# A change to a kernel

A Trainium2 kernel in raw Bass. Each change is traced through the code before it is run; then its result is given, and at the end why.

## The inputs

From the reference program:

~~~python
D_MODEL = 1024
BATCH = 1
SEQ = 1024
DEPTH = 1
MIX_WIDTH = D_MODEL
HG_HEADS = 4
HG_DK = 128
HG_DV = 128
HG_KEY_WIDTH = HG_HEADS * HG_DK
HG_VAL_WIDTH = HG_HEADS * HG_DV
HG_CHUNK = 64
ATT_HEADS = 8
ATT_KV_HEADS = 2
ATT_GROUP = ATT_HEADS // ATT_KV_HEADS
ATT_HD = 64
ATT_Q_WIDTH = ATT_HEADS * ATT_HD
ATT_KV_WIDTH = ATT_KV_HEADS * ATT_HD
WINDOW = 128
ATT_BLOCK = 128
HG_COLS = 2 * HG_KEY_WIDTH + 2 * HG_VAL_WIDTH
ATT_COLS = ATT_Q_WIDTH + 2 * ATT_KV_WIDTH
IN_COLS = HG_COLS + ATT_COLS
D_FF = 2816
CONV_W = 3
EPS = 1e-6
POOL_WINDOWS = (2, 4, 8, 16)
N_POOL_GROUPS = len(POOL_WINDOWS)
POOL_GROUP_DIM = D_MODEL // 8
POOL_W = N_POOL_GROUPS * POOL_GROUP_DIM
FOX_HEADS = 8
FOX_HEAD_DIM = 64
FOX_W = FOX_HEADS * FOX_HEAD_DIM
Q_BLOCK = 128
OFF_POOL = 0
OFF_Q = OFF_POOL + POOL_W
OFF_K = OFF_Q + FOX_W
OFF_V = OFF_K + FOX_W
OFF_F = OFF_V + FOX_W
OFF_GP = OFF_F + FOX_HEADS
OFF_GF = OFF_GP + D_MODEL
IN_W = OFF_GF + D_MODEL
N_MEM = 256
X_HEADS = 4
def setup_inputs(seed=0):
    out = dict(first_inputs(seed))
    for name, value in second_inputs(seed + 1).items():
        if name != "x":
            out[name + "_2"] = value
    return out
def setup_inputs(seed=0):
    import zlib
    import numpy as np
    out = dict(_drawn_inputs(seed))
    spreads = {}
    factors = {'b_attn': 3.208,
     'hg_norm_w': 4.715,
     'sinks': 8.0,
     'norm_ffn_w': 3.562,
     'conv_b': 4.933,
     'conv_b_2': 8.0}
    for name, (base, spread) in spreads.items():
        noise = np.random.default_rng([zlib.crc32(name.encode()), seed]).standard_normal(out[name].shape)
        drawn = base * np.exp(spread * noise) if base else spread * noise
        out[name] = __import__('jax').numpy.asarray(drawn.astype(out[name].dtype))
    for name, factor in factors.items():
        out[name] = (out[name] * factor).astype(out[name].dtype)
    return out
~~~

## The kernel

This version passes the check below. Parts that the changes do not touch are left out, as marked.

~~~python
from contextlib import ExitStack
import concourse.bass as bass
from concourse import mybir
F32 = mybir.dt.float32
F32R = mybir.dt.float32r
BF16 = mybir.dt.bfloat16
I32 = mybir.dt.int32
U8 = mybir.dt.uint8
ALU = mybir.AluOpType
ACT = mybir.ActivationFunctionType
AX = mybir.AxisListType
P = 128
T = 1024
D = 1024
KT = D // P
# ... lines 16 to 23 left out
HG = 4
# ... lines 25 to 83 left out
        for slot, _ in chunks:
            used[slot] += iters
    return out
def program(nc, a, out):
    segments = weight_segments(a)
    bases = segment_bases(segments)
    def use(name, pos, i):
        slot = segments[name][1][pos][0]
        assert [s for s, _ in segments[name][1]].count(slot) == 1
        return bases[name][slot] + i
# ... lines 94 to 101 left out
    with ExitStack() as ctx:
# ... lines 103 to 113 left out
        UH, UHf = two_names("UH", [P, KT, T])
# ... lines 115 to 142 left out
        def pair(n):
            return PS[:, 2 * n:2 * n + 2, :].rearrange("p b n -> p (b n)")
# ... lines 145 to 152 left out
        zq1 = dram("zq1", (HG * P, T))
        zf1 = dram("zf1", (HG * P, T))
        zg1 = dram("zg1", (HG * P, T))
# ... lines 156 to 169 left out
        w_ready = [sem(f"w_ready{s}") for s in range(3)]
# ... lines 171 to 173 left out
        def release(seg, pos, counter, first, each):
            released[seg, pos] = (counter, first, each)
# ... lines 176 to 226 left out
        class Enter(Stage):
            def setup(self):
# ... lines 229 to 235 left out
                self.hi, self.lo = [c(f"half_hi{h}", KT) for h in range(2)], [c(f"half_lo{h}", KT) for h in range(2)]
# ... lines 237 to 323 left out
            def scaled_tiles(self, pe, h, ks):
                for k in ks:
# ... lines 326 to 328 left out
                    if k >= 4:
                        pe.wait_ge(*self.lo[h](k - 1 if (h, k // 2) == (1, 3) else k - 3))
# ... lines 331 to 351 left out
            def vector(self, dve):
# ... lines 353 to 378 left out
                def low(h):
                    for k in range(KT):
                        dve.wait_ge(*self.hi[h](k + 1))
                        dve.scalar_tensor_tensor(out=UL[:, k, half(h)], in0=PS[:, self.bank(h, k), :], scalar=pc("norm_mix_w", k),
                                                 in1=UH[:, k, half(h)].bitcast(F32), op0=ALU.mult, op1=ALU.subtract).then_inc(self.lo[h].sem, 1)
# ... lines 384 to 411 left out
        class HalfNorm:
            def __init__(self, phases, banks, y=None, residual=None, store=False, on_tensor=(), kept=False):
# ... lines 414 to 424 left out
                self.hi, self.lo = s("hi", KT * split), s("lo", KT * split)
# ... lines 426 to 567 left out
            def low_weighted(self, dve, h, ks):
                for k in ks:
                    dve.wait_ge(*self.hi[h](k + 1))
                    dve.scalar_tensor_tensor(out=UL[:, k, half(h)], in0=XT[:, k, half(h)], scalar=pc(self.phases[-1][1], k),
                                             in1=UH[:, k, half(h)].bitcast(F32), op0=ALU.mult, op1=ALU.subtract).then_inc(self.lo[h].sem, 1)
            def low(self, dve, h, k):
                dve.wait_ge(*self.hi[h](k + 1))
                dve.tensor_tensor(UL[:, k, half(h)], self.weighted_input(h, k), UH[:, k, half(h)].bitcast(F32),
                                  ALU.subtract).then_inc(self.lo[h].sem, 1)
            def split(self, dve, h, ks):
                p = len(self.phases) - 1
                if not ks:
                    return
                for k in ks:
                    if self.kept and k == 0:
                        dve.wait_ge(*self.stored[h](64))
                    if k >= 2:
                        dve.wait_ge(*self.lo[h](k - 1))
                    self.scaled(dve, h, p, k, self.weighted_input(h, k), XT[:, k, half(h)], k, self.u_ready[h])
                    if k >= 1:
                        self.low(dve, h, k - 1)
                if ks[-1] == KT - 1:
                    self.low(dve, h, KT - 1)
        class Join(Stage):
            follows = True
            def __init__(self, name, first, segs, norm):
                self.first, self.segs, self.norm = first, segs, norm
                super().__init__(name)
            def setup(self):
                self.full, self.free = self.count("full", 2 * KT), self.count("free", 2 * KT)
                self.res = [self.count(f"res{h}", 16) for h in range(2)]
                for h, seg in enumerate(self.segs):
                    for pos in range(2):
                        release(seg, pos, self.full, h * KT + 2 * pos + 2, 4)
            def tile(self, pe, n):
                first = self.first
                h, t = n // KT, n % KT
                seg, pos, i, f = self.segs[h], t // 2 % 2, t // 4, t % 2
                slot = segments[seg][1][pos][0]
                if f == 0:
                    pe.wait_ge(w_ready[slot], use(seg, pos, i) + 2)
                if n == 0:
                    pe.wait_ge(*first.lo(1))
                    pe.wait_ge(*first.o_lo(HG - 1))
                if t == 0:
                    pe.wait_ge(*first.wo_lo(16 if h else 12))
                pe.wait_ge(*(self.free(n - 3) if n >= 4 else first.pt_done(16) if n >= 2 else first.mx(16)))
                H, L = weights(slot, KT)
                for k in range(KT):
                    half_tiles(pe, H, L, (f,), k, KT, h, {f: n % 4}, self.full)
                if n == KT + 1:
                    self.norm.add_up(pe, 0, 0)
            def tensor(self, pe):
                for n in range(3, 2 * KT):
                    self.tile(pe, n)
            def scalar(self, act):
                norm = self.norm
                act.wait_ge(*self.first.wo_full(16))
                act.wait_ge(*self.first.lo(1))
                for h in range(2):
                    act.dma_start(XT[:, :, half(h)], xres.rearrange("(k p) t -> p k t", p=P)[:, :, half(h)]).then_inc(self.res[h].sem, 16)
                for n in range(2 * KT):
                    h, t = n // KT, n % KT
                    act.wait_ge(*self.free(n + 1))
                    norm.square(act, h, 0, t, XT[:, t, half(h)])
                    if t % 2:
                        norm.keep_pair(act, h, t // 2)
                    if n == KT + 1:
                        norm.rstd(act, 0, 0)
                    if n >= KT + 2 and t < 6:
                        norm.high(act, 0, (2 * t - 4, 2 * t - 3))
                norm.rstd(act, 1, 0)
            def vector(self, dve):
                norm = self.norm
                for n in range(2 * KT):
# ... lines 643 to 646 left out
                    dve.tensor_tensor(XT[:, t, half(h)], PS[:, n % 4, :], XT[:, t, half(h)], ALU.add).then_inc(self.free.sem, 1)
# ... lines 648 to 652 left out
        class FFN(Stage):
# ... lines 654 to 710 left out
            def tokens_of(self, c, f):
                return pair(2 * (c % 2) + f)
# ... lines 713 to 778 left out
            def head(self, pe):
                for h in range(2):
                    for slot, full in ((0, self.g_full), (1, self.u_full)):
                        if h == 0 and slot < len(self.before):
                            pe.wait_ge(*self.before[slot])
                        if h == 0:
                            pe.wait_ge(w_ready[slot], bases[self.seg + "_head"][slot] + 2)
                        H, L = weights(slot, KT)
                        for k in range(KT):
                            self.norm.beside(pe, h, slot, k)
                            if slot == 0:
                                pe.wait_ge(*self.norm.lo[h](k + 1))
# ... lines 791 to 1007 left out
            def vector(self, dve):
# ... lines 1009 to 1074 left out
                dve.wait_ge(*norm.lo[0](KT))
# ... lines 1076 to 1085 left out
                dve.wait_ge(*norm.lo[1](KT))
# ... lines 1087 to 1170 left out
                dve.wait_ge(*then.lo[0](KT))
# ... lines 1172 to 1181 left out
                dve.wait_ge(*then.lo[1](KT))
# ... lines 1183 to 1188 left out
            def sync(self, sp):
                down = a["w_down_2" if self.second else "w_down"].rearrange("o (k p) n -> p (o k) n", p=P)
                acts = act_rows.rearrange("(k p) t -> p k t", p=P)
                def load_strip(c):
                    if c < 2:
                        sp.wait_ge(w_ready[c], bases[self.seg + "_head"][c] + 2)
# ... lines 1195 to 1298 left out
                        pool.wait_ge(*self.product(2 * self.GROUPS - 1, 4 if slot else 3))
                    else:
                        pool.wait_ge(*self.chunk_done(n - 3))
                    for j in range(5):
                        if j < 4:
                            cols = slice(j * HALF, (j + 1) * HALF)
                            pool.tensor_copy(wh[slot][:, cols], raw[n % 2][:, cols]).then_inc(self.rows_hi.sem, 1)
                        if j:
                            cols = slice((j - 1) * HALF, j * HALF)
                            pool.wait_ge(*self.rows_hi(4 * n + j))
                            ins = pool.tensor_tensor(wl[slot][:, cols], raw[n % 2][:, cols], wh[slot][:, cols].bitcast(F32), ALU.subtract)
                    ins.then_inc(self.rows_ready.sem, 1)
                for c in range(2 * self.GROUPS):
                    units(c)
                for n in range(self.CHUNKS):
                    rows(n)
            def held(self):
                return {self.SLOTS[n % 3]: self.chunk_done(n) for n in range(self.CHUNKS - 3, self.CHUNKS)}
        class First(Stage):
            follows = True
            CHUNKS = (("v", 0, "in1_v_mk", 0), ("mk", 0, "in1_v_mk", 1), ("mk", 1, "mem", 0), ("mv", 0, "mem", 1), ("mv", 1, "mem_g", 0),
                      ("g", 0, "mem_g", 1), ("f", 1, "in1_fq2", 0), ("q", 1, "in1_fq2", 1), ("v", 1, "in1_vg2", 0), ("g", 1, "in1_vg2", 1),
                      ("a", 0, "in1_a_kv", 0), ("kv", 0, "in1_a_kv", 1), ("a", 1, "in1_a2", 0))
            AHEAD = 8
            STEPS = 9
            HEADS_AT = (9, 11, 13)
            def __init__(self, name, enter):
                self.enter = enter
                super().__init__(name)
            @staticmethod
            def parts(what):
                return 1 if what in ("mk", "mv") else 4
            @staticmethod
            def beside(h):
                return range(8) if h < HG - 1 else (0, 1, 2, 3, 5)
            def setup(self):
                c = counter
                n = sum(self.parts(what) for what, _, _, _ in self.CHUNKS)
                self.n = n
                self.h_full, self.h_done = c("project_full", 4), c("project_z_done", 4)
                self.q_full, self.q_done = c("projecttokens_full", n), c("projecttokens_free", n)
                self.zst = [c(f"project_z_stored{j}", 16 * uses) for j, uses in enumerate((2, 2, 11, 10))]
                release("in1_fq", 0, self.h_full, 2, 0)
                release("in1_fq", 1, self.h_full, 4, 0)
                at = 0
                for what, _, seg, pos in self.CHUNKS:
                    at += self.parts(what)
                    release(seg, pos, self.q_full, at, 0)
                self.m_full, self.m_hi, self.m_lo = c("half_acc1", KT), c("half_hi0", KT), c("half_lo0", KT)
                per_head = {"f_loaded": 16, "q_loaded": 16, "v_loaded": 16, "g_loaded": 16, "fk": 2, "scan": 8, "dd": 14, "ex": 7, "mr": 7, "pl": 8, "pr": 8, "e0": 2}
                def s(what):
                    return c("hgrn_" + what, HG * per_head.get(what, 1))
# ... lines 1351 to 1355 left out
                self.sq, self.ss, self.l2, self.r2, self.n1, self.n2, self.hi, self.lo = (
                    s(x) for x in ("sq", "ss", "l2", "r2", "n1", "n2", "hi", "lo"))
# ... lines 1358 to 1370 left out
                self.wV_turned, self.wV_ready, self.o_hi, self.o_lo = c("hgrn_wV_turned", 1), c("hgrn_wV_ready", 1), s("o_hi"), s("o_lo")
                self.s_full, self.m_ready, self.e_done = c("attend_s_full", 16), c("attend_m_ready", 16), c("attend_exp_done", 16)
                self.mx, self.inv, self.p_ready = c("attend_mx", 16), c("attend_inv", 32), c("attend_den", 32)
                self.pt_full, self.pt_done = c("attend_pt_full", 16), c("attend_pt_copied", 16)
                self.wo_full, self.wo_hi, self.wo_lo = c("attend_o_full", 16), c("turnheads_hi", 16), c("turnheads_free", 16)
# ... lines 1376 to 1383 left out
            def first_tiles(self, pe):
                for h in range(2):
                    for pos in range(2):
                        if h == 0:
                            pe.wait_ge(w_ready[pos], use("in1_fq", pos, 0) + 2)
                        H, L = weights(pos, KT)
                        for k in range(KT):
                            if pos == 0:
                                pe.wait_ge(*self.enter.lo[h](max(k + 1, 4) if h else k + 1))
# ... lines 1393 to 1395 left out
            def products(self, pe):
                n = 0
                for what, _, seg, pos in self.CHUNKS:
                    slot = segments[seg][1][pos][0]
                    pe.wait_ge(w_ready[slot], use(seg, pos, 0) + 2)
                    H, L = weights(slot, KT)
                    for part in range(self.parts(what)):
                        pe.wait_ge(*(self.q_done(n - 1) if n >= 2 else self.h_done(1)))
                        bank = PS[:, n % 2, :]
                        tokens, u = (), (UH, UL)
                        if what == "v":
                            tokens = (2 * part, 2 * part + 1)
                        elif what == "mv":
                            tokens, u = (0, 1), UM
                            pe.wait_ge(*self.m_lo(KT))
                        if what == "mk":
                            pe.wait_ge(*self.m_lo(KT))
                            for f in range(2):
                                for k in range(KT):
                                    for j, (w, x) in enumerate(((H, UM[0]), (H, UM[1]), (L, UM[0]))):
                                        mm = pe.matmul(bank[:, f * MEM:(f + 1) * MEM], w[:, k, f * P:(f + 1) * P], x[:, k, :],
                                                       start=(k == 0 and j == 0), stop=(k == KT - 1 and j == 2))
# ... lines 1418 to 1423 stand in the diff
                        for y, t in enumerate(tokens):
                            out = bank[:, y * CH:(y + 1) * CH]
                            for k in range(KT):
                                for j, (w, x) in enumerate(((H, u[0]), (L, u[0]), (H, u[1]))):
                                    mm = pe.matmul(out, x[:, k, t * P:(t + 1) * P], w[:, k, :],
                                                   start=(k == 0 and j == 0), stop=(k == KT - 1 and j == 2))
                        mm.then_inc(self.q_full.sem, 1)
                        n += 1
                        yield
            def memory_tiles(self, pe):
                pe.wait_ge(*self.enter.by_dve(6))
                for k in range(KT):
                    if k in (0, 2, 4):
                        pe.wait_ge(*self.h_done(k // 2 + 2))
                    if k >= 6:
                        pe.wait_ge(*self.m_lo(k - 5))
                    for b in range(2):
                        tr = pe.transpose(self.memory_tile(k)[:, b * P:(b + 1) * P], MN[:, b, k * P:(k + 1) * P], ident[:])
                    tr.then_inc(self.m_full.sem, 1)
            def memory_tile(self, k):
                return PS[:, 2 + k % 6, 0:MEM]
            def sums(self, pe, h):
                pe.wait_ge(*self.sq(h + 1))
                pe.wait_ge(*self.kc(h + 1))
                if h == HG - 1:
                    pe.wait_ge(*self.wV_ready(1))
                for x in range(2):
                    mm = pe.matmul(pair(1)[:, half(x)], ones[:], self.o[:, half(x)], start=True, stop=True)
                mm.then_inc(self.ss.sem, 1)
            def head_step(self, pe, h, p):
                def c(t, n):
                    return t[:, n * P:(n + 1) * P]
                if p == 0:
# ... lines 1457 to 1462 left out
                    for n in range(NBLK):
                        mm = pe.matmul(c(pair(1), n), c(self.k, n), c(self.q, n), start=True, stop=True)
# ... lines 1465 to 1476 left out
                    pe.wait_ge(*self.pr(h * 8 + 1))
                    self.sums(pe, h - 1)
                if p == 3:
                    pe.wait_ge(*self.ke(h + 1))
                    pe.wait_ge(*(self.l2(h) if h else self.pr(1)))
                    for n in range(NBLK):
                        mm = pe.transpose(c(pair(1), n), c(self.KE, n), ident[:])
                    mm.then_inc(self.tk.sem, 1)
                if p == 4:
                    pe.wait_ge(*self.kc(h + 1))
                    pe.wait_ge(*self.v_loaded(h * 16 + 16))
                    if h:
                        pe.wait_ge(*self.n1(h))
                    for n in range(NBLK):
                        mm = pe.matmul(c(pair(3), n), c(self.KET, n), c(self.v, n), start=True, stop=True)
                    mm.then_inc(self.kv.sem, 1)
                if p == 8:
                    pe.wait_ge(*self.pr(h * 8 + 8))
                    pe.wait_ge(*self.st(h * 7 + 7))
                    pe.wait_ge(*self.q0(h + 1))
                    for n in range(NBLK):
                        mm = pe.matmul(c(pair(3), n), c(self.v, n), c(self.ST, n), start=True, stop=n == 0)
# ... lines 1499 to 1507 stand in the diff
                pe.wait_ge(*self.vz_done)
                pe.wait_ge(*self.kc(HG))
                for n in range(NBLK):
                    mm = pe.transpose(pair(1)[:, n * P:(n + 1) * P], self.vz[:, n * P:(n + 1) * P], ident[:])
                mm.then_inc(self.wV_turned.sem, 1)
            def window(self, pe, products):
                def scores(u):
                    g, b = u // 8, u % 8
                    k0, nk = self.window_keys(b)
                    if b == 0:
                        pe.wait_ge(*self.w_loaded[g](64))
                    if u == 0:
                        pe.wait_ge(*self.pr(HG * 8))
                    elif u <= self.SPREAD:
                        pe.wait_ge(*self.mx(u))
                    elif u == self.SPREAD + 1:
                        pe.wait_ge(*self.q_done(self.n))
                    else:
                        pe.wait_ge(*self.mx(u - 1))
                    for i in range(4):
                        r, t = i // 2, i % 2
                        rows = slice(r * 64, (r + 1) * 64)
                        mm = pe.matmul(self.scores_at(u)[:, i * CH:i * CH + nk * P], self.wQ[2 * g + t][rows, b * P:(b + 1) * P],
                                       self.wK[g][rows, k0 * P:(k0 + nk) * P], start=True, stop=True)
                    mm.then_inc(self.s_full.sem, 1)
                def turn(u):
                    k0, nk = self.window_keys(u % 8)
                    pe.wait_ge(*self.p_ready(2 * u + 2))
                    pe.wait_ge(*(self.pt_done(u) if u >= 1 else self.l2(HG)))
                    for j in range(nk):
                        for i in range(4):
                            tr = pe.transpose(PS[:, 2 + j, i * P:(i + 1) * P], self.wP[u % 3][:, i * CH + j * P:i * CH + (j + 1) * P], ident[:])
                    tr.then_inc(self.pt_full.sem, 1)
                def values(u):
                    g, b = u // 8, u % 8
                    k0, nk = self.window_keys(b)
                    pe.wait_ge(*self.pt_done(u + 1))
                    if u == 0:
                        pe.wait_ge(*self.wV_ready(1))
                    pe.wait_ge(*(self.wo_lo(u - 1) if u >= 2 else self.n1(HG)))
                    for r in range(2):
                        for j in range(nk):
                            mm = pe.matmul(PS[r * 64:(r + 1) * 64, 6 + u % 2, 0:CH], self.wV[:, (k0 + j) * P + g * 64:(k0 + j) * P + (g + 1) * 64],
                                           self.wPT[u % 2][j][:, r * CH:(r + 1) * CH], start=j == 0, stop=j == nk - 1)
                    mm.then_inc(self.wo_full.sem, 1)
                for t in range(16 + 3):
                    if t < 16:
                        scores(t)
                    if t == 0:
                        self.sums(pe, HG - 1)
                    if 0 <= t - 2 < 16:
                        turn(t - 2)
                    if 0 <= t - 3 < 16:
                        values(t - 3)
                    if t < self.SPREAD:
                        next(products)
                    if t >= 16:
                        self.then.tile(pe, t - 16)
            def tensor(self, pe):
                self.first_tiles(pe)
                products = self.products(pe)
                for n in range(self.AHEAD):
                    next(products)
                    if n == 1:
                        self.memory_tiles(pe)
                for h in range(HG):
                    for p in range(self.STEPS):
                        self.head_step(pe, h, p)
                        if p in self.beside(h):
                            next(products)
                        if h == HG - 1 and p == 6:
                            self.turn_values(pe)
                self.window(pe, products)
            def scalar(self, act):
                uses, stored = [0] * 4, {}
                battn = PCOL["b_attn"][1]
                def store(j, dst, z, name):
                    act.dma_start(dst, z).then_inc(self.zst[j].sem, 16)
                    uses[j] += 16
                    stored[name] = self.zst[j](uses[j])
                for j, (z, func, scale) in enumerate(((zf1, ACT.Sigmoid, 1.0), (zf1, ACT.Sigmoid, 1.0), (zq1, ACT.Copy, HG_SCALE), (zq1, ACT.Copy, HG_SCALE))):
                    if j == 0:
                        act.wait_ge(*self.enter.stored[0](16))
                    act.wait_ge(*self.h_full(j + 1))
                    act.activation(sc(j * T, T), pair(j), func, scale=scale).then_inc(self.h_done.sem, 1)
                    act.wait_ge(*self.h_done(j + 1))
                    store(j, z[(j % 2) * P:(j % 2 + 1) * P, :], sc(j * T, T), "ffqq"[j] + str(j % 2))
                def evacuations():
                    n, tile = 0, 0
                    for what, i, seg, pos in self.CHUNKS:
                        for part in range(self.parts(what)):
# ... lines 1599 to 1603 left out
                            first = part % 2 == 0
                            if first and uses[j]:
# ... lines 1606 to 1625 left out
                            if what in ("mk", "mv") or not first:
# ... lines 1627 to 1640 left out
                            yield
# ... lines 1642 to 1674 left out
                def squares(h):
# ... lines 1676 to 1678 left out
                    act.activation(self.o, pair(3), ACT.Square).then_inc(self.sq.sem, 1)
                def log_of_sums(h):
                    act.wait_ge(*self.ss(h + 1))
                    act.activation(self.R, pair(1), ACT.Ln, bias=eps, scale=1.0 / P).then_inc(self.l2.sem, 1)
# ... lines 1683 to 1685 left out
                def head_step(h, p):
# ... lines 1687 to 1700 left out
                    if p == 1:
                        decay(1)
                        if h + 1 < HG:
# ... lines 1704 to 1712 left out
                    if p == 4:
                        act.wait_ge(*self.tk(h + 1))
                        act.activation(self.KET, pair(1), ACT.Copy).then_inc(self.kc.sem, 1)
# ... lines 1716 to 1724 left out
                    if p == 7 and h + 1 < HG:
# ... lines 1726 to 1728 left out
                    if h == HG - 1:
                        if p == 6:
                            load_queries(0)
                        if p == 7:
                            act.wait_ge(*self.kv(HG))
                            load_keys(0)
                            load_keys(1)
                        if p == 8:
                            act.wait_ge(*self.mr(HG * LEVELS))
                            act.wait_ge(*self.q0(HG))
                            load_queries(1)
                            act.wait_ge(*self.wV_turned(1))
                            act.activation(self.wV, pair(1), ACT.Copy).then_inc(self.wV_ready.sem, 1)
                def load_queries(t):
                    load(self.wQ[t], aq1[t * P:(t + 1) * P, :], self.w_loaded[t // 2], f"a{t}")
# ... lines 1744 to 1746 left out
                for h in range(HG):
                    for p in range(self.STEPS):
                        head_step(h, p)
                        if p == 8 and h + 1 < HG:
# ... lines 1751 to 1753 left out
                last = HG - 1
# ... lines 1755 to 1764 left out
                def turned(u):
                    n = self.window_keys(u % 8)[1] * HALF
                    act.wait_ge(*self.pt_full(u + 1))
                    if u == 1:
                        act.wait_ge(*self.n1(HG))
                    if u >= 2:
                        act.wait_ge(*self.wo_full(u - 1))
                    act.activation(sc((3 + u % 2) * T, n), pair(1)[:, 0:n], ACT.Copy).then_inc(self.pt_done.sem, 1)
                def high(u):
                    g, b = u // 8, u % 8
                    act.wait_ge(*self.wo_full(u + 1))
                    act.activation(UH[:, 4 + 2 * g:6 + 2 * g, b * P:(b + 1) * P], PS[:, 6 + u % 2, 0:CH].rearrange("p (t n) -> p t n", t=2),
                                   ACT.Copy).then_inc(self.wo_hi.sem, 1)
                for t in range(16 + 4):
                    if 0 <= t - 4 < 16:
                        high(t - 4)
                    if 0 <= t - 2 < 16:
                        turned(t - 2)
                    if t < 16:
                        probs(t)
                    if t in self.HEADS_AT:
                        h = self.HEADS_AT.index(t)
                        act.wait_ge(*self.o_loaded(16))
                        act.activation(UH[:, h, :], ULf[:, h, :], ACT.Copy).then_inc(self.o_hi.sem, 1)
                    if t == 1:
                        root(last)
                    if t == 4:
                        act.wait_ge(*self.n2(HG))
# ... lines 1793 to 1802 stand in the diff
            def columns(self, what, u):
                return sm[:, what * 8 + (u % 2) * 4:what * 8 + (u % 2) * 4 + 4]
            def vector(self, dve):
                for k in range(KT):
                    dve.wait_ge(*self.m_hi(k + 1))
                    dve.scalar_tensor_tensor(out=UM[1][:, k, :], in0=self.memory_tile(k), scalar=pc("mem_g_2", k), in1=UM[0][:, k, :].bitcast(F32),
                                             op0=ALU.mult, op1=ALU.subtract).then_inc(self.m_lo.sem, 1)
                def halves(t, m):
                    v = t.rearrange("p (n h m) -> p n h m", h=2, m=m)
                    return v[:, :, 0, :], v[:, :, 1, :]
                def normed(h):
                    dve.wait_ge(*self.r2(h + 1))
                    dve.scalar_tensor_tensor(out=self.o, in0=pair(3), scalar=pc("hg_norm_w"), in1=self.R,
                                             op0=ALU.mult, op1=ALU.mult).then_inc(self.n1.sem, 1)
                def gated(h):
                    dve.wait_ge(*self.n1(h + 1))
                    dve.wait_ge(*self.g_loaded(h * 16 + 16))
                    dve.tensor_tensor(self.o, self.o, self.g, ALU.mult).then_inc(self.n2.sem, 1)
                def head_step(h, p):
                    def exponents(l):
                        m = 64 >> l
                        b0, b1 = halves(self.b, m)
# ... lines 1825 to 1871 left out
                    if p == 1:
# ... lines 1873 to 1875 left out
                        dve.tensor_tensor(self.ST.rearrange("p (n t) -> p n t", n=NBLK),
                                          pair(1).rearrange("p (n t) -> p n t", n=NBLK),
# ... lines 1878 to 1895 left out
                    if p == 7:
                        dve.wait_ge(*self.kv(h + 1))
                        for n in range(NBLK - 1):
                            s0, s1 = slice(n * P, (n + 1) * P), slice((n + 1) * P, (n + 2) * P)
                            if n == 0:
                                dve.tensor_copy(self.S[:, s1], pair(3)[:, s0]).then_inc(self.st.sem, 1)
                            else:
                                dve.wait_ge(*self.st(h * 7 + n))
                                dve.scalar_tensor_tensor(out=self.S[:, s1], in0=self.S[:, s0], scalar=self.ends[:, n:n + 1],
                                                         in1=pair(3)[:, s0], op0=ALU.mult, op1=ALU.add).then_inc(self.st.sem, 1)
                for h in range(HG):
# ... lines 1907 to 1909 left out
                def maximum(u):
                    g = u // 8
                    nk = self.window_keys(u % 8)[1]
                    mx, nm, es = self.columns(0, u), self.columns(1, u), self.columns(2, u)
# ... lines 1914 to 1916 left out
                    for i in range(4):
                        m = dve.tensor_tensor_reduce(out=self.wP[u % 3][:, i * CH:i * CH + nk * P], in0=self.scores_at(u)[:, i * CH:i * CH + nk * P],
                                                     in1=band[:, (2 - nk) * P:2 * P], scale=1.0, scalar=-3.0e38, op0=ALU.add, op1=ALU.max,
                                                     accum_out=mx[:, i:i + 1])
                    m.then_inc(self.mx.sem, 1)
                    dve.wait_ge(*self.mx(u + 1))
# ... lines 1923 to 1926 left out
                    dve.scalar_tensor_tensor(out=pairs(nm), in0=pairs(mx), scalar=-0.125, in1=by_parity(nsink), op0=ALU.mult, op1=ALU.min)\
# ... lines 1928 to 1942 left out
                def low(u):
# ... lines 1944 to 1946 left out
                    dve.tensor_tensor(t, PS[:, 6 + u % 2, 0:CH].rearrange("p (t n) -> p t n", t=2),
                                      UH[:, 4 + 2 * g:6 + 2 * g, b * P:(b + 1) * P].bitcast(F32), ALU.subtract).then_inc(self.wo_lo.sem, 1)
                last = HG - 1
                for t in range(16 + 4):
# ... lines 1951 to 1958 left out
                    if t == 5:
                        dve.wait_ge(*self.hi(1))
                        dve.tensor_tensor(UL[:, last, :], self.o, UH[:, last, :].bitcast(F32), ALU.subtract).then_inc(self.lo.sem, 1)
                    if 0 <= t - 4 < 16:
                        low(t - 4)
                    if t - 1 in self.HEADS_AT:
                        h = self.HEADS_AT.index(t - 1)
                        dve.wait_ge(*self.o_hi(h + 1))
                        dve.tensor_tensor(UL[:, h, :], ULf[:, h, :], UH[:, h, :].bitcast(F32), ALU.subtract).then_inc(self.o_lo.sem, 1)
        class Second(Stage):
# ... lines 1969 to 1977 left out
            def setup(self):
# ... lines 1979 to 1996 left out
                self.s_full, self.mx, self.m_ready, self.e_done = c("attend_s_full", n), c("attend_mx", n), c("attend_m_ready", n), c("attend_exp_done", n)
# ... lines 1998 to 2006 left out
                self.turned_loaded, self.hi, self.lo = [c(f"second_loaded{j}", 16) for j in range(3)], c("turnheads_hi", 8), c("turnheads_free", 8)
# ... lines 2008 to 2035 left out
            def head(self, pe):
                norm = self.norm
                for h in range(2):
                    for pos in range(2):
                        slot = segments["in2_pool"][1][pos][0]
                        if h == 0:
                            pe.wait_ge(w_ready[slot], use("in2_pool", pos, 0) + 2)
                        H, L = weights(slot, KT)
                        for k in range(KT):
                            if pos == 0:
                                pe.wait_ge(*norm.lo[h](k + 1))
                            half_tiles(pe, H, L, (0, 1), k, KT, h, (4 * pos + h, 4 * pos + 2 + h), self.p_full if h else None)
                            norm.between(pe, h, pos, k)
            def quantum(self, pe, n):
# ... lines 2050 to 2059 left out
                if n == 0 or n >= 2 and part == 0:
                    pe.wait_ge(w_ready[slot], use(seg, pos, 0) + 2)
# ... lines 2062 to 2079 left out
            def mix(self, pe, g):
# ... lines 2081 to 2084 left out
                for h in range(2):
                    mm = pe.matmul(pair(2 + g % 2)[:, half(h)], self.pool_w[:, g * P:(g + 1) * P], sc(2 * T + h * HALF, HALF),
                                   start=True, stop=True)
                mm.then_inc(self.m_full.sem, 1)
            def gate(self, pe, q, ks):
# ... lines 2090 to 2093 left out
                if ks[0] == 0:
                    if q % 4 == 0:
                        pe.wait_ge(w_ready[slot], use(seg, pos, 0) + 2)
# ... lines 2097 to 2100 left out
            def scores(self, pe, u):
# ... lines 2102 to 2105 left out
                if u:
                    pe.wait_ge(*self.mx(u))
                else:
                    pe.wait_ge(*self.q_done(24))
                for r in range(2):
                    pe.matmul(pair(r)[:, b * P:n], identb[:], bmask[:, 1, :], start=True, stop=False, skip_group_check=True)
                for c in range(0, n, HALF):
                    e = min(c + HALF, n)
                    for r in range(2):
                        rows = slice(r * 64, (r + 1) * 64)
                        mm = pe.matmul(pair(r)[:, c:e], self.Q[j % 2][rows, b * P:n], self.K[j % 2][rows, c:e],
# ... lines 2117 to 2143 left out
            def tensor(self, pe):
# ... lines 2145 to 2156 left out
                for t in range(self.UNITS + 2):
                    first, second, third = (0, 4, 4) if t < 27 else {27: (2, 2, 0), 28: (2, 2, 0), 29: (0, 2, 2), 30: (2, 2, 0)}.get(t, (0, 0, 0))
                    if t < self.UNITS:
                        self.scores(pe, t)
                    gates(first)
# ... lines 2162 to 2171 left out
            def scalar(self, act):
                for g in range(4):
                    act.wait_ge(*self.p_full(g + 1))
                    act.activation(self.u[g], pair(g), ACT.Copy).then_inc(self.p_done.sem, 1)
# ... lines 2176 to 2183 left out
                def mixed(g):
# ... lines 2185 to 2187 left out
                    act.activation(self.mixed[g % 2], pair(2 + g % 2), ACT.Copy, scale=pc("pool_scale_2", g)).then_inc(self.m_done.sem, 1)
# ... lines 2189 to 2253 left out
                for t in range(self.UNITS + 2):
# ... lines 2255 to 2275 left out
                    if t % 8 == 1 and t // 8 < 3:
                        if t > 1:
                            act.wait_ge(*self.mx(t - 1))
                        self.load(act, t // 8 + 1)
                    if t == 25:
                        act.wait_ge(*self.mx(24))
# ... lines 2282 to 2298 left out
            def vector(self, dve):
# ... lines 2300 to 2340 left out
                def maximum(u):
                    j, mx = u // 8, self.columns(0, u)
# ... lines 2343 to 2345 left out
                    for r in range(2):
                        p = self.probs(u, r)
                        n = self.blocks(u) * P // 2
                        m = dve.tensor_tensor_reduce(out=p, in0=pair(r)[:, 0:n], in1=self.bias[j % 2][r][:, 0:n], scale=1.0, scalar=-3.0e38,
                                                     op0=ALU.add, op1=ALU.max, accum_out=mx[:, r:r + 1])
                    m.then_inc(self.mx.sem, 1)
                    dve.wait_ge(*self.mx(u + 1))
                    dve.tensor_scalar(self.columns(1, u), mx, -0.125, None, ALU.mult).then_inc(self.m_ready.sem, 1)
# ... lines 2354 to 2362 left out
                for t in range(self.UNITS + 2):
# ... lines 2364 to 2369 left out
                    for g in range(4 if t == self.UNITS else 0):
                        dve.wait_ge(*self.hi(g + 1))
                        dve.tensor_tensor(UL[:, g, :], XTf[:, g * T:(g + 1) * T], UH[:, g, :].bitcast(F32), ALU.subtract).then_inc(self.lo.sem, 1)
        class Branches(Stage):
# ... lines 2374 to 2377 left out
            def setup(self):
                def s(what, n):
                    return self.count(what, n)
                self.full, self.free, self.used, self.gate = s("full", 16), s("free", 16), s("used", 8), s("gate", 16)
# ... lines 2382 to 2384 left out
            def tile(self, pe, n):
                i, pos, f = n // 8, n // 4 % 2, n % 4
                slot = segments["branches"][1][pos][0]
                if f == 0:
                    pe.wait_ge(w_ready[slot], use("branches", pos, i) + 2)
                if n == 0:
                    pe.wait_ge(*self.second.mx(32))
                if n == 2:
                    pe.wait_ge(*self.second.pt_act(self.second.even[32]))
                if n == 3:
                    pe.wait_ge(*self.second.pt_dve(self.second.odd[32]))
                    pe.wait_ge(*self.second.o_done(32))
                if n >= 4:
                    pe.wait_ge(*self.free(n - 3))
                H, L = weights(slot, 4)
                for k in range(4):
                    if n in (0, 4):
                        pe.wait_ge(*self.second.lo(n + k + 1))
                    for j, (w, u) in enumerate(((H, UH), (H, UL), (L, UH))):
                        for h in range(2):
                            mm = pe.matmul(PS[:, 2 * f + h, :], w[:, k, f * P:(f + 1) * P], u[:, 4 * pos + k, half(h)],
                                           start=(k == 0 and j == 0), stop=(k == 3 and j == 2))
                mm.then_inc(self.full.sem, 1)
# ... lines 2408 to 2410 left out
            def load(self, act, n):
                i, pos, f = n // 8, n // 4 % 2, n % 4
                if n >= 4:
                    act.wait_ge(*(self.free(n - 3) if (n - 4) // 4 % 2 == 0 else self.used((n - 4) // 8 * 4 + f + 1)))
# ... lines 2415 to 2441 left out
            def vector(self, dve):
                second = self.second
                def low(k):
                    dve.wait_ge(*second.hi(4 + k + 1))
                    dve.tensor_tensor(UL[:, 4 + k, :], (aHf, aLf)[k // 2][:, k % 2, :], UH[:, 4 + k, :].bitcast(F32), ALU.subtract).then_inc(second.lo.sem, 1)
                for n in range(16):
# ... lines 2448 to 2454 left out
                    if pos == 0:
                        dve.tensor_tensor(x, pair(f), g, ALU.mult).then_inc(self.free.sem, 1)
                    else:
                        dve.tensor_tensor(g, pair(f), g, ALU.mult).then_inc(self.free.sem, 1)
                        dve.wait_ge(*self.free(n + 1))
# ... lines 2460 to 2462 left out
        class Chain(Stage):
# ... lines 2464 to 2468 left out
            def setup(self):
# ... lines 2470 to 2478 left out
                self.o_hi, self.o_lo, self.xo_full = c("turnheads_hi", 8), c("turnheads_free", 8), c("join_full", 2 * KT)
# ... lines 2480 to 2503 left out
            def mix_tiles(self, pe):
                norm = self.mixed
                def part(n, ks):
                    h, t = n // KT, n % KT
                    pos, i, f = t // 2 % 2, t // 4, t % 2
                    if f == 0 and ks[0] == 0:
                        pe.wait_ge(w_ready[pos], use(("mix_a", "mix_b")[h], pos, i) + 2)
                    if ks[0] == 0:
                        pe.wait_ge(*(self.branches.free(13 + n // 2) if n < 4 else norm.sq[(n - 4) // KT]((n - 4) % KT + 1)))
# ... lines 2513 to 2524 left out
            def query_tile(self, pe, h, j, ks=range(KT)):
                norm, n, pos, f = self.mixed, 4 * h + j, j // 2, j % 2
                if ks[0] == 0:
                    if h == 0 and f == 0:
                        pe.wait_ge(w_ready[pos], use("xq", pos, 0) + 2)
                    pe.wait_ge(*(norm.sq[1](5 + n) if n < 2 else self.xq_done(n - 1)))
                H, L = weights(pos, KT)
                for k in ks:
                    if j == 0:
                        pe.wait_ge(*norm.lo[h](k + 1))
# ... lines 2535 to 2562 left out
            def values(self, pe, g):
# ... lines 2564 to 2566 left out
                if g >= 1:
                    pe.wait_ge(*self.o_lo(g))
# ... lines 2569 to 2572 left out
            def out_tile(self, pe, n, ks=range(4)):
# ... lines 2574 to 2576 left out
                if h == 0 and f == 0:
                    pe.wait_ge(w_ready[pos], use("xo", pos, 0) + 2)
                if ks[0] == 0:
# ... lines 2580 to 2585 left out
                    elif t < 6:
                        pe.wait_ge(*(self.pt1(8) if t == 4 else self.o_lo(8)))
# ... lines 2588 to 2590 left out
                for k in ks:
                    if t < 4:
                        pe.wait_ge(*self.o_lo(4 * h + k + 1))
# ... lines 2594 to 2648 left out
            def scalar(self, act):
# ... lines 2650 to 2656 left out
                act.wait_ge(*self.branches.second.lo(8))
# ... lines 2658 to 2748 left out
            def vector(self, dve):
# ... lines 2750 to 2787 left out
                def low(g):
                    dve.wait_ge(*self.o_hi(g + 1))
                    dve.tensor_tensor(UL[:, g % 4, half(g // 4)], PS[:, 7, :], UH[:, g % 4, half(g // 4)].bitcast(F32),
                                      ALU.subtract).then_inc(self.o_lo.sem, 1)
# ... lines 2792 to 2854 left out
        class Closing:
# ... lines 2856 to 2868 left out
            def turn(self, pe, i):
# ... lines 2870 to 2875 left out
                for k in range(KT):
                    tr = pe.transpose(pair(2)[:, k * P:(k + 1) * P], XT[:, k, b * P:(b + 1) * P], ident[:])
# ... lines 2878 to 2923 left out
        first = First("first", enter)
        norm_ffn1 = HalfNorm([("split", "norm_ffn_w")], ((4,), (5,)), kept=True)
        join = first.then = Join("out1", first, ("out1_a", "out1_b"), norm_ffn1)
        final = HalfNorm([("scale", "final_norm_w"), ("split", "mix_pre_g_2")], ((4, 5), (5, 7)), store=True)
        ffn1 = FFN("ffn1", "ffn1", False, norm_ffn1, (join.free(2 * KT),), final)
        final.added = ffn1.y_free
        second = Second("second", final)
        second.then = branches = Branches("branches", second)
# ... lines 2932 to 2934 left out
        branches.then = Chain("chain", branches, mixed, joined)
# ... lines 2936 to 2941 left out
        def _(sp):
            enter.load(sp, 0)
            enter.load(sp, 1)
            for seg, (iters, chunks) in segments.items():
                def body(i):
                    seen = set()
                    for slot, src in chunks:
                        for other in ((0, 2) if slot != 1 else (1,)):
                            used = bases[seg][other] + ((1 if other in seen else 0) if other in [c[0] for c in chunks] else 0)
                            if other in [c[0] for c in chunks]:
                                sp.wait_ge(w_ready[other], i + (used + 1))
                                apart(sp)
                            else:
                                sp.wait_ge(w_ready[other], used + 1)
# ... lines 2956 to 2970 left out
        def _(pool):
# ... lines 2972 to 2976 left out
            for s in range(3):
                pool.sem_inc(w_ready[s], 1)
# ... lines 2979 to 2997 left out
            for seg, (iters, chunks) in segments.items():
                def body(i, first=False):
                    for pos, (slot, src) in enumerate(chunks):
                        ap = src(i)
                        m = ap.shape[1] * ap.shape[2]
                        u = use(seg, pos, i)
                        pool.wait_ge(raw_loaded[slot], u * 16 + 16)
                        if not first:
# ... lines 3006 to 3019 left out
                        low.then_inc(w_ready[slot], 1)
                body(0, first=True)
# ... lines 3022 to 3059 left out
~~~

## The check

Each version is built for the chip and then run in the instruction-level simulator with its race detector on. The run must end, and the outputs must be finite and agree with the reference within bounds. A version can fail by a data race, a semaphore race, a deadlock, NaN or inf, wrong values, a read of memory that it has not written, or a refusal by the build. The simulator fills memory that was never written with NaN and refuses most reads of bytes that still belong to an earlier tile. The race detector takes semaphore waits and drains, with what follows from them, as order. Queue order serves between TensorE's matmuls and transposes, except in the row-tile case below; on another engine it does not order a compute instruction's write after an earlier compute instruction's read, whatever the distance. It also counts as data races, when nothing orders them, two engines on one PSUM bank and 32-partition quadrant, reads included; two matmuls from different row tiles of one tiling mode into one bank and quadrant; and two Pool instructions in which different Q7 cores both read or both write the same 16 partitions, the cores being counted from each operand's start partition. A wait on an engine's compute instruction covers its earlier compute instructions. Most reads of SBUF or PSUM bytes last written under another tensor's name are refused, padding included.

## Change 1, to the kernel above

~~~diff
--- before.py
+++ after.py
@@ -1418,6 +1418,8 @@
                         elif not tokens:
                             f, h = part // 2, part % 2
                             for k in range(KT):
+                                if k == KT // 2 and n >= self.n - self.SPREAD // 2:
+                                    yield
                                 for j, (w, x) in enumerate(((H, UH), (H, UL), (L, UH))):
                                     mm = pe.matmul(bank, w[:, k, f * P:(f + 1) * P], x[:, k, half(h)],
                                                    start=(k == 0 and j == 0), stop=(k == KT - 1 and j == 2))
@@ -1499,9 +1501,9 @@
                         if n:
                             mm = pe.matmul(c(pair(3), n), c(self.S, n), c(self.Q0, n), start=False, stop=True)
                     mm.then_inc(self.oo.sem, 1)
-            SPREAD = 3
+            SPREAD = 6
             def scores_at(self, u):
-                return pair(2) if u <= self.SPREAD else pair(2 * (u % 2))
+                return pair(2) if u <= self.SPREAD or u % 2 == 0 else pair(0)
             def window_keys(self, b):
                 return (0, 1) if b == 0 else (b - 1, 2)
             def turn_values(self, pe):
@@ -1793,10 +1795,11 @@
                         act.activation(UH[:, last, :], self.o, ACT.Copy).then_inc(self.hi.sem, 1)
                     if t == 0:
                         log_of_sums(last)
-                    if t < self.SPREAD:
+                    if t < self.SPREAD and t % 2:
                         next(evacuated)
+                    if t == self.SPREAD // 2:
+                        load_queries(2)
                     if t == self.SPREAD:
-                        load_queries(2)
                         load_queries(3)
                         act.wait_ge(*self.o_stored(16 * last))
                         act.dma_start(ULf[:, 0:last, :], o1.rearrange("(k p) t -> p k t", p=P)).then_inc(self.o_loaded.sem, 16)
~~~

### Trace

1. Hunks in order.
- `products`: a mid-tile `yield` at `k == KT // 2` for `n >= self.n - self.SPREAD // 2`. It touches banks 0/1, operands UH/UL and `q_full`.
- `SPREAD` goes 3 → 6. This moves the score waits, the number of `next(products)` calls and `scores_at`.
- `scores_at`: `pair(2)` (banks 4, 5) for u ≤ 6 or even u, else `pair(0)` (banks 0, 1).
- ScalarE window: `next(evacuated)` at t = 1, 3, 5, `load_queries(2)` at t = 3, and `load_queries(3)` with the ULf load at t = 6.

2. Does the generator count close? The parts sum to 4 + 4·1 + 8·4 = 40. AHEAD gives 8, heads 0–2 give 24 and head 3 gives 5, so 37 tiles are issued before the window. Tiles 37, 38, 39 are each split in two, and six `next` calls cover them. They belong to `("a", 1)`, parts 1, 2, 3. PE issues 37 at t = 0/1, 38 at t = 2/3 and 39 at t = 4/5. Step count agrees.

3. Can the open accumulation group be damaged? Tiles 37, 38, 39 use banks 1, 0, 1. Between halves PE writes banks 4, 5 (scores), 2, 3 (turn) and 6 (values). The Trainium skill on PSUM says that `first_mm` clears only the bank containing the output, so the halves still add up.

4. Score banks. For u = 1..6, `mx(u)` covers unit u-1 in `pair(2)`. u = 7 enters `pair(0)` after `q_done(40)`. u = 8 waits `mx(7)`, covering unit 6. u = 9 waits `mx(8)`, covering unit 7. u = 15 now sits in banks 0, 1, and Join tile 0 waits `first.mx(16)`. Each reuse has its wait.

5. Deadlock? Tile 39 waits `q_done(38)`, the evacuation of tile 37 at ScalarE t = 1, which needs the tile finished at PE t = 1. `scores(7)` needs the evacuation at t = 5, fed by PE t = 5, whose predecessors need only earlier ScalarE work. No cycle appears in the printed lines.

6. `load_queries(2)` at t = 3: a2 is completed by tile 37, evacuated at t = 1, so the store precedes the load in program order. The bytes behind `wQ[2]` and the evacuation staging are left out, so nothing is concluded on them.
The ULf load at t = 6 follows the evacuation of tile 39 at t = 5.

7. UH is still a product operand while the window overwrites it. `high(0)` at t = 4 writes `UH[:, 4:6, 0:128]`. Tile 38 (part 2, h = 0) reads those tokens. Its evacuation at ScalarE t = 3 has to follow `q_full(39)`, the completed tile. Tile 39 (part 3, f = 1, h = 1) reads tokens 512–1023. `high(0)` and `high(1)` touch only tokens 0–255, and `high(2)` comes after the evacuation at t = 5. No overlap there.

8. The other UH write at t = 4 is `act.activation(UH[:, last, :], self.o, ACT.Copy)`, with last = 3 and all 1024 tokens. Does tile 39 finish reading k = 3 first? Its first half, k = 0..3, is issued at PE t = 4, after `scores(4)`, `turn(2)` and `values(1)`, and reads `x[:, 3, half(1)]` from UH twice and UL once.
ScalarE before that write has `high(0)` waiting `wo_full(1)` (PE t = 3), `turned(2)` waiting `pt_full(3)` (issued before tile 39), `probs(4)` on unit 4, and `n2(HG)`, from the DVE chain `n1`/`g_loaded`. The latest evacuation is tile 38, at t = 3. None covers the k = 3 matmuls of tile 39, whose only increment is `q_full` 40 at PE t = 5. Before the change ScalarE had evacuated tile 39 at t = 2, so that order existed; the move to t = 5 puts it after the write.

9. The same gap on VectorE: at t = 5 `UL[:, last, :]` is written after `hi(1)`, which follows the unordered ScalarE write, while tile 39 reads UL at k = 3. Printed DVE waits contain no `q_full(40)`. Some of the DVE waits are left out, but the UH write on ScalarE comes earlier in the chain.

10. Weighing. Splitting, banks and semaphore counts hold. The missing order is between the matmul reads of `UH[:, 3, 512:1024]` in tile 39 and ScalarE's copy into UH row 3 at t = 4. The detector would report it whatever the timing; wrong values would need an unlucky schedule. A data race is forecast.

Verdict before the run: it fails with a data race (chance of passing: 6 in 100).

### Result

The version failed with a data race.

~~~text
RaceCondition: Single-core race (core 0)
WRITE(UH) without proper synchronization with prior op READ(UH) which is PE instruction #2019, but this WRITE is only synchronized with PE instructions through #2003.
Prior Instruction I-6028 :  PE Matmult out=[dt.float32@PS_set+512:[[4096, 128], [1, 512]]] in=[dt.float32r@UH_set+3584:[[8192, 128], [1, 512]], dt.float32r@WL_set+4992:[[7680, 128], [1, 128]]] start_tensor_calc=False stop_tensor_calc=False tile_size=(128, 128) tile_position=(0, 0) 
Current Instruction I-18320 : ACT Activation wait:S[hgrn_n2]>=4 out=[dt.float32r@UH_set+3072:[[8192, 128], [1, 1024]]] in=[dt.float32@XTf_49_set+6144:[[8192, 128], [1, 1024]], 0, 1, 0] func=ActivationFunctionType.Copy  update:S[hgrn_hi]++1
~~~

## Trying a fix

Step 8 found this fault. PE Matmult I-6028 reads `UH_set+3584`, row 3 from token 512, in tile 39. Activation I-18320 writes `UH_set+3072` after only `hgrn_n2`, ordered through PE #2003, not #2019. Copy must follow the t = 5 evacuation; step 9's VectorE write must keep its distance behind it.

~~~diff
--- before.py
+++ after.py
@@ -1791,5 +1791,5 @@
                     if t == 1:
                         root(last)
-                    if t == 4:
+                    if t == self.SPREAD:
                         act.wait_ge(*self.n2(HG))
                         act.activation(UH[:, last, :], self.o, ACT.Copy).then_inc(self.hi.sem, 1)
@@ -1960,5 +1960,5 @@
                     if t == 3:
                         gated(last)
-                    if t == 5:
+                    if t == self.SPREAD + 1:
                         dve.wait_ge(*self.hi(1))
                         dve.tensor_tensor(UL[:, last, :], self.o, UH[:, last, :].bitcast(F32), ALU.subtract).then_inc(self.lo.sem, 1)
~~~

At t = 6 the copy follows the evacuation of tile 39, which likely waits `q_full(40)`, and `hi(1)` carries that order to the UL write at t = 7. VectorE stays one step behind, so `probs(6)` is not starved, and `lo(1)` is needed only by Join. The longer life of `self.o` and the left-out staging and `wQ[2]` bytes could still hide a second fault, but `self.o` already outlived several window steps. Chance of passing: 77 in 100.

The patched version passed the check.

The run confirms that no race, deadlock or wrong value is left under the check; the patched version was not run on a chip. The patch cures the fault and keeps the split tiles and `SPREAD = 6`. It gives up the early place of row 3's high and low parts, each two steps later. Neither hunk was tested alone. The forecast guessed at left-out lines for the evacuation's wait and for `probs(6)`.

## Why change 1 failed

The deciding rule is that a write on one engine must be ordered by semaphores, directly or through a chain of waits, after another engine's earlier read of the same bytes. The Trainium skill's architecture overview says that the engines run in parallel, order comes only through semaphores, and unsynchronized access to one memory is a real hazard. A chip is therefore exposed too (not run): if the copy came early enough there, tile 39 would read overwritten activations. Before the change, the evacuation of tile 39 at t = 2 protected these lines.

The trace in hindsight. Step 8 decided it, naming both accesses and the order lost when the evacuation moved to t = 5.

Step 9's "The same gap on VectorE" is unproven: `scores(5)` is issued after tile 39's first half, so if the left-out lines put `maximum(5)` and a wait on its scores before the UL write, the k = 3 reads are covered. The first run stopped at UH, and the patched version moves both writes, so neither run settles it.

Steps 6 and 7 lean on left-out evacuation waits and staging. The patched version keeps the split tiles, the score banks and the early `load_queries(2)`, and the check found no fault in them.

To carry over. When a change delays or splits operand reads and moves the evacuation that followed them, list every later overwrite of those operands, on any engine, and check which wait still covers the last read.
